# A change to a kernel

A Trainium2 kernel in raw Bass. Each change is traced through the code before it is run; then its result is given, and at the end why.

## The inputs

From the reference program:

~~~python
D_MODEL = 1024
BATCH = 1
SEQ = 256
DEPTH = 1
HEAD_DIM = 64
A_Q_HEADS = 8
A_KV_HEADS = 2
A_WINDOW = 128
B_GROUPS = ((128, 1), (512, 4), (2048, 16))
B_HEADS_PER_GROUP = 8
A_WIDTH = A_Q_HEADS * HEAD_DIM
B_WIDTH = B_HEADS_PER_GROUP * HEAD_DIM
N_BRANCHES = 2
N_BUCKETS = 32
MAX_DISTANCE = 1024
REL_HEADS = A_Q_HEADS + len(B_GROUPS) * B_HEADS_PER_GROUP
PROJ_SIZES = (A_WIDTH, A_KV_HEADS * HEAD_DIM, A_KV_HEADS * HEAD_DIM,
              len(B_GROUPS) * B_WIDTH, len(B_GROUPS) * B_WIDTH, len(B_GROUPS) * B_WIDTH,
              A_WIDTH, B_WIDTH, N_BRANCHES * D_MODEL)
IN_WIDTH = sum(PROJ_SIZES)
EPS = 1e-6
NEG_INF = -1e30
DEPTH_2 = 2
BRANCH_W = D_MODEL // 2
N_BRANCH = 3
NSA_HEADS = 8
NSA_GROUPS = 2
NSA_HPG = NSA_HEADS // NSA_GROUPS
NSA_DH = BRANCH_W // NSA_HEADS
NSA_KV = NSA_GROUPS * NSA_DH
CMP_BLOCK = 32
CMP_STRIDE = 16
CMP_HIDDEN = 2 * NSA_DH
SEL_BLOCK = 64
SEL_TOPK = 8
WINDOW = 512
Q_BLOCK = 128
RET_HEADS = 4
RET_DK = RET_DV // 2
def setup_inputs(seed=0):
    out = dict(first_inputs(seed))
    for name, value in second_inputs(seed + 1).items():
        if name != "x":
            out[name + "_2"] = value
    return out
def setup_inputs(seed=0):
    import zlib
    import numpy as np
    out = dict(_drawn_inputs(seed))
    spreads = {}
    factors = {'norm_gain': 8.0,
     'q_norm_a': 8.0,
     'k_norm_a': 8.0,
     'q_norm_b': 8.0,
     'k_norm_b': 8.0,
     'sink_a': 8.0,
     'b_merge': 8.0,
     'cmp_pe_k_2': 29.328,
     'ret_gn_2': 23.12,
     'conv_b_2': 162.706,
     'conv_ln_b_2': 51.696,
     'rel_table_2': 8.0,
     'norm_mix_2': 8.0,
     'cmp_w1_k_2': 8.0,
     'cmp_w2_k_2': 8.0,
     'cmp_pe_v_2': 8.0,
     'cmp_w1_v_2': 8.0,
     'cmp_w2_v_2': 8.0,
     'conv_w_2': 5.464,
     'conv_ln_g_2': 50.353,
     'norm_mlp_2': 8.0}
    for name, (base, spread) in spreads.items():
        noise = np.random.default_rng([zlib.crc32(name.encode()), seed]).standard_normal(out[name].shape)
        drawn = base * np.exp(spread * noise) if base else spread * noise
        out[name] = jnp.asarray(drawn.astype(out[name].dtype))
    for name, factor in factors.items():
        out[name] = (out[name] * factor).astype(out[name].dtype)
    return out
~~~

## The kernel

This version passes the check below. Parts that the changes do not touch are left out, as marked.

~~~python
from contextlib import ExitStack
import itertools
import numpy as np
import concourse.bass as bass
from concourse import mybir
F32 = mybir.dt.float32
F32R = mybir.dt.float32r
ALU = mybir.AluOpType
ACT = mybir.ActivationFunctionType
AX = mybir.AxisListType
P = 128
TOKENS, D = 256, 1024
NB = TOKENS // P
KC = D // P
HD = 64
H = 8
# ... lines 17 to 22 left out
LAYERS = 2
GROUPS = ((128, 1), (512, 4), (2048, 16))
N_CMP, CMP_STRIDE, CMP_LEN = 15, 16, 32
# ... lines 26 to 30 left out
A_BIAS, B_BIAS = 2 * 3 * P, 5 * P
# ... lines 32 to 38 left out
FIRST = 20
# ... lines 40 to 63 left out
LAYER_HALVES = halves_of(LAYER_PANELS, ())
N_HALVES = len(LAYER_HALVES)
BY_TRANSFER = [f"{p}/1" for p in LAYER_WIDE[2:]]
BY_COLUMNS = ("cb", "ca", "k4", "q", *[f"ff{i}" for i in range(FF_PANELS)])
# ... lines 68 to 85 left out
def make_plan(panels, slots):
    plan = {(p, s): [] for p in panels for s in range(KC)}
# ... lines 88 to 153 left out
    return sum(not last_half(h, p, halves) for h, p in halves[:i])
# ... lines 155 to 160 left out
    def __init__(self, names, buffers, before=None):
        self.before = before or [0] * buffers
# ... lines 163 to 168 left out
        self.after = count
        self.each = [c - b for c, b in zip(count, self.before)]
class Part:
    def __init__(self, tiles, panels, halves, high, names, l):
        self.turns = dict(tile=tiles, panel=panels, half=halves, high=high)
        self.halves = names
        self.l = l
    def turn(self, kind, name):
        t = self.turns[kind]
        b, before = t.at[name]
        return b, before if self.l is None else self.l * t.each[b] + before
# ... lines 180 to 182 left out
TILES_2 = Turns(LAYER_TILES, TILES, TILES_1.after)
PANELS_2 = Turns(LAYER_PANELS, 2, PANELS_1.after)
HALVES_2 = Turns([h for h, _ in LAYER_HALVES], SLOTS, HALVES_1.after)
HIGH_1 = Turns([h for h, _ in FIRST_HALVES], HI_SLOTS)
HIGH_2 = Turns([h for h, _ in LAYER_HALVES], HI_SLOTS, HIGH_1.after)
# ... lines 188 to 221 left out
LOW_OF_BRANCH = (AREA_2["yc"], AREA_2["brT_lo"], within("L", 0, 1024))
# ... lines 223 to 228 left out
def block_kernel(nc, a, out):
    ctx = ExitStack()
    with ctx:
# ... lines 232 to 240 left out
        hT = ctx.enter_context(nc.sbuf_tensor("hT", [P, 2, KC, TOKENS], F32R))
# ... lines 242 to 247 left out
        first = sb("first", FIRST)
# ... lines 249 to 255 left out
        panel = [ctx.enter_context(nc.psum_tensor(f"panel{i}", [P, 2, 512], F32)) for i in range(2)]
        heads_out = ctx.enter_context(nc.psum_tensor("heads_out", [P, 2, TOKENS], F32))
# ... lines 258 to 260 left out
        def backwards(start, n, step=1, end=TOEP):
            first = end - 1 - start
            last = first - (n - 1) * step
            return slice(first, last - 1 if last else None, -step)
# ... lines 265 to 318 left out
        x_high = sem("operand_high_part_ready")
# ... lines 320 to 322 left out
        half_loaded = [sem(f"half{i}_loaded") for i in range(SLOTS)]
        half_used = sem("half_used")
# ... lines 325 to 328 left out
        merged_high = sem("merged_high_part_ready")
# ... lines 330 to 402 left out
        def count(part, first_block, each, n):
            return n if part.l is None else part.l * each + (first_block + n)
        PER = dict(half_used=(len([1 for h, p in FIRST_HALVES if not last_half(h, p, FIRST_HALVES)]),
# ... lines 406 to 410 left out
        def wait_used(eng, part, name):
            p = dict(part.halves)[name]
            if p.startswith("cmpH"):
                wait_done(eng, tile_done, part, "tile", p)
            elif last_half(name, p, part.halves):
                wait_done(eng, panel_done, part, "panel", p)
            else:
                n = used_before(name, part.halves)
                eng.wait_ge(half_used, count(part, PER["half_used"][0], PER["half_used"][1], n + 1))
        def width_of(name):
            return 4 * 280 if name.startswith("vsg") else 4 * 256 if name.startswith("kava") else HALF
        def places(part, n):
            if n < len(part.halves):
                name = part.halves[n][0]
                slot, before = part.turn("half", name)
                return name, slot, before, part.turns["high"].at[name][0]
            name = LAYER_HALVES[n - len(part.halves)][0]
            slot, before = HALVES_2.at[name]
            if part.l is not None:
                before = part.l * HALVES_2.each[slot] + (HALVES_2.each[slot] + before)
            return name, slot, before, HIGH_2.at[name][0]
        def past_end(part, n):
            return part.l == LAYERS - 1 and n >= len(part.halves)
        def round_half(act, part, n):
            if past_end(part, n):
                return
            name, slot, before, hi = places(part, n)
            if n >= HI_SLOTS:
                wait_used(act, part, part.halves[n - HI_SLOTS][0])
            act.wait_ge(half_loaded[slot], before * 16 + 16)
            w = width_of(name)
            act.activation(ring_lo[:, SLOTS + hi, 0:w], ring[:, slot, 0:w], ACT.Copy).then_inc(high_ready, 1)
            if by_transfer(part, n):
                act.activation(ring_lo[:, slot, 0:w], ring[:, slot, 0:w], ACT.Copy, scale=-1.0).then_inc(negated, 1)
        def by_transfer(part, n):
            if part.l is None:
                return n >= len(part.halves) and LAYER_HALVES[n - len(part.halves)][0] in BY_TRANSFER
            return LAYER_HALVES[n % N_HALVES][0] in BY_TRANSFER
        def lows_by_vector(part, n):
            if part.l is None:
                return min(n + 1, len(FIRST_HALVES)) + sum(h not in BY_TRANSFER for h, _ in LAYER_HALVES[:max(0, n + 1 - len(FIRST_HALVES))])
            done = sum(h not in BY_TRANSFER for h, _ in LAYER_HALVES[:n + 1]) + sum(h not in BY_TRANSFER for h, _ in LAYER_HALVES[:max(0, n + 1 - N_HALVES)])
            return len(FIRST_HALVES) + part.l * len(BY_VECTOR) + done
        def index_of(part, half):
            return [h for h, _ in part.halves].index(half)
        def round_after(act, part, *used):
            for half in used:
                round_half(act, part, index_of(part, half) + HI_SLOTS)
        def low_half(g, part, n):
            if past_end(part, n):
                return
            name, slot, _, hi = places(part, n)
# ... lines 463 to 466 left out
            g.tensor_tensor(ring_lo[:, slot, 0:w], ring[:, slot, 0:w], ring_lo[:, SLOTS + hi, 0:w], ALU.subtract).then_inc(low_ready, 1)
        def x_columns():
            return one("mgt")[:, 0:KC * TOKENS].rearrange("p (k t) -> p k t", k=KC)
        def qa_parts(k):
            slot, hi = (part_1.turns[t].at[f"qa/{k // 4}"][0] for t in ("half", "high"))
            cs = slice(k % 4 * 512, (k % 4 + 1) * 512)
            return ring[:, slot, cs], ring_lo[:, SLOTS + hi, cs], ring_lo[:, slot, cs]
        def qa_count(k):
            return k - k // 4
        def next_ready(part, i, b):
            return (0 if part.l is None else 4 * (part.l + 1)) + 2 * i + b + 1
# ... lines 478 to 497 left out
        def wait_products(eng, part, u):
            q = u // 2
            if part.l is not None:
# ... lines 501 to 542 left out
        def _(sp):
            for n, (i, s, end) in enumerate(QA_CHUNKS):
                slot = part_1.turn("half", f"qa/{i}")[0]
                ready = half_loaded[slot] if end == 4 else qa_loaded[n - i]
                sp.dma_start(ring[:, slot, s * 512:end * 512], a["w_first"][i][:, s * 512:end * 512]).then_inc(ready, 16)
            def load_half(part, name, source):
                i = [h for h, _ in part.halves].index(name)
                slot = part.turn("half", name)[0]
                if i >= SLOTS:
                    wait_used(sp, part, part.halves[i - SLOTS][0])
# ... lines 553 to 612 left out
            for l in range(LAYERS):
# ... lines 614 to 620 left out
                if l == LAYERS - 1:
                    continue
# ... lines 623 to 630 left out
            for b in range(NB):
                for c, ready in enumerate((result_high, result_ready)):
                    cs = slice(c * 512, (c + 1) * 512)
                    sp.wait_ge(ready, b + 1)
# ... lines 635 to 637 left out
            for s in range(SLOTS):
                sp.wait_ge(half_loaded[s], 16 * (HALVES_2.after[s] + (LAYERS - 1) * HALVES_2.each[s]))
        @block.tensor
        def _(pe):
            def tile_for(part, name):
                b, before = part.turn("tile", name)
                if part.l is not None or before:
                    pe.wait_ge(tile_evicted[b], before)
                return tile[b], tile_done[b]
            def panel_for(part, name):
                b, before = part.turn("panel", name)
                if part.l is not None or before:
                    pe.wait_ge(panel_evicted[b], before * 2)
                return panel[b], panel_done[b]
            def wait_evicted(part, name):
                b, before = part.turn("tile", name)
                pe.wait_ge(tile_evicted[b], before + 1)
            def tile_after(part, name, names):
                for n in names:
                    if part.turn("tile", n)[0] != part.turn("tile", name)[0]:
                        wait_evicted(part, n)
                return tile_for(part, name)
            def wait_parts(part, name):
                if part.l is not None and name in BY_TRANSFER:
                    slot = part.turn("half", name)[0]
                    pe.wait_ge(low_added[slot], 16 * (part.l * len(TRANSFERS[slot]) + TRANSFERS[slot].index(name) + 1))
                else:
                    pe.wait_ge(low_ready, lows_by_vector(part, index_of(part, name)))
                return parts_of(part, name)
            def parts_of(part, name):
                return ring_lo[:, SLOTS + part.turn("high", name)[0], :], ring_lo[:, part.turn("half", name)[0], :]
            def both_parts(part, name):
# ... lines 670 to 682 stand in the diff
                                pe.matmul(ps[:, b, 0:width], t[:, 4 * i + k, b * P:(b + 1) * P], hi[:, k, :], start=(i == k == 0 and t is of[0]),
                                          stop=False)
                        def low_weights(k, b):
                            return pe.matmul(ps[:, b, 0:width], of[0][:, 4 * i + k, b * P:(b + 1) * P], lo[:, k, :], start=False,
                                             stop=(i == len(halves) - 1 and k == 3))
                        for quarter in range(4):
                            if quarter < 2:
                                for n in range(3):
                                    high_weights((3 * quarter + n) // 2, (3 * quarter + n) % 2)
                            elif quarter == 2:
                                for b in range(NB):
                                    high_weights(3, b)
                                wait_parts(part, half)
                                for b in range(NB):
                                    low_weights(0, b)
                            else:
                                for k in range(1, 4):
                                    for b in range(NB):
                                        mm = low_weights(k, b)
                                mm.then_inc(done if i == len(halves) - 1 else half_used, 1)
                            if plan:
                                for e in plan[name, 4 * i + quarter]:
                                    step(*e)
                            if 4 * i + quarter in after:
                                after[4 * i + quarter]()
                        continue
                    if by_block and i == len(halves) - 1:
                        wait_parts(part, half)
                        for b in range(NB):
                            for k in range(4):
                                high, low = (t[:, 4 * i + k, b * P:(b + 1) * P] for t in of)
                                pe.matmul(ps[:, b, 0:width], high, hi[:, k, :], start=False, stop=False)
                                pe.matmul(ps[:, b, 0:width], high, lo[:, k, :], start=False, stop=False)
                                mm = pe.matmul(ps[:, b, 0:width], low, hi[:, k, :], start=False, stop=(k == 3))
                            mm.then_inc(done if b else first_block_done, 1)
                        continue
            def columns_out(part, name):
                ps, done = panel_for(part, name)
                for i in range(2):
                    hi, lo = (w.rearrange("p (k n) -> p k n", k=KC) for w in wait_parts(part, f"{name}/{i}"))
                    for m in range(2):
                        cols, to = slice(m * P, (m + 1) * P), ps[:, i, m * TOKENS:(m + 1) * TOKENS]
                        for k in range(KC):
                            pe.matmul(to, hi[:, k, cols], hT_hi[:, k, :], start=(k == 0), stop=False)
                            pe.matmul(to, hi[:, k, cols], hT_lo[:, k, :], start=False, stop=False)
                            mm = pe.matmul(to, lo[:, k, cols], hT_hi[:, k, :], start=False, stop=(k == KC - 1))
                    mm.then_inc(half_used if i == 0 else done, 1)
            def wide_columns_out(part, i, groups=1, before_last=None, after={}):
                n = KC // groups
                for group in range(groups):
                    if group:
                        before_last()
                    for j in range(2):
                        name = f"ff{i}{j}"
                        if group == 0:
                            ps, done = panel_for(part, name)
                        else:
                            b, _ = part.turn("panel", name)
                            ps, done = panel[b], panel_done[b]
                        hi, lo = (w.rearrange("p (k n) -> p k n", k=KC) for w in wait_parts(part, f"ff{i}/{j}"))
                        for m in range(2):
                            cols = slice(m * P, (m + 1) * P)
                            chunks = range(n * group, n * group + n)
                            for k in chunks:
                                pe.matmul(ps[:, m, :].rearrange("p (s t) -> p s t", s=2), hi[:, k, cols], hT[:, :, k, :], start=(k == 0),
                                          stop=(k == KC - 1), skip_group_check=True)
                            for k in chunks:
                                mm = pe.matmul(ps[:, m, 0:TOKENS], lo[:, k, cols], hT_hi[:, k, :], start=False, stop=(k == KC - 1),
                                               skip_group_check=True)
                            if group == 0 and 2 * j + m in after:
                                after[2 * j + m]()
                        if group == groups - 1:
                            mm.then_inc(done, 1)
            def turn(part, name, source, n=4, rows=P):
                ps, done = tile_for(part, name)
                for i in range(n):
                    mm = pe.transpose(ps[0:rows, i * P:(i + 1) * P], source(i), ident[:, :])
                mm.then_inc(done, 1)
            def turn_columns(part, name, rows, i, ready, base):
                pe.wait_ge(ready, base + (i + 1))
                for b in range(NB):
                    turn(part, f"{name}{b}{i}", lambda c: rows[:, b, (4 * i + c) * P:(4 * i + c + 1) * P])
            def columns_ready(part, name, i):
                for b in range(NB):
# ... lines 767 to 773 stand in the diff
                pe.wait_ge(h_ready, next_ready(part, i, b))
                turn(part, f"n{b}{i}", lambda c: tok[:, b, (4 * i + c) * P:(4 * i + c + 1) * P])
            def turn_next_at(part, i, at):
                return {at + b: lambda b=b: turn_next(part, i, b) for b in range(NB)}
            def operand_ready(part, name):
                for b in range(NB):
                    for i in range(2):
                        wait_evicted(part, f"{name}{b}{i}")
            of_h = (hT_hi, hT_lo)
            two_halves = lambda n: [f"{n}/0", f"{n}/1"]
            part = part_1
            pe.wait_ge(zeros_ready, 1)
            zeros = parts(AREA_1["L"], 2048, P + 512)
            for _ in range(WARM):
                pe.matmul(heads_out[:, :, :].rearrange("p c t -> p (c t)"), zeros[:, 0:P], zeros[:, P:P + 512], start=True, stop=True)
            def first_panel_products():
                ps, done = panel_for(part, "qa")
                def low_weights(k):
# ... lines 792 to 795 left out
                    for b in range(NB):
                        mm = pe.matmul(ps[:, b, :], hT_hi[:, k, b * P:(b + 1) * P], qa_parts(k)[2], start=False, stop=(k == KC - 1))
                    if k == 3:
                        mm.then_inc(half_used, 1)
                    elif k == KC - 1:
                        mm.then_inc(done, 1)
# ... lines 802 to 821 left out
            for n, p in enumerate(FIRST_PANELS[:10]):
                between = {3: lambda: turn_heads(0)} if p == "qb0" else {}
                if p == "qa":
                    first_panel_products()
                    continue
                if p == "qb0":
                    pe.wait_ge(ident_loaded, 16)
                rows_out(part, p, of_h, two_halves(p), 256 if p == "kava" else 512, after=between)
# ... lines 830 to 839 left out
            def scores_first(p, g):
                pair = units[2 * p:2 * p + 2]
                outs = [tile_for(part, score_tile(unit, g)) for unit in pair]
                mm = [None, None]
                for b in range(NB):
                    bs, to = slice(b * P, (b + 1) * P), slice(b * TOKENS, (b + 1) * TOKENS)
                    if pair[0][0] == "A":
                        for i, (_, h, _) in enumerate(pair):
                            r, c = head_rows(h)
                            mm[i] = pe.matmul(outs[i][0][:, to], qaT[r, c, bs], kaT[r, :], start=True, stop=True)
                    elif g == 0:
                        for i, (_, h, _) in enumerate(pair):
                            r, c = slice(HD * (h % 2), HD * (h % 2) + HD), h // 2
                            mm[i] = pe.matmul(outs[i][0][:, to], qbT[r, 0, c, bs], kbT[r, 0, c, :], start=True, stop=True)
                    else:
                        for j, group in enumerate((2, 1)):
                            s = b * TOKENS + j * P
                            for i, (_, h, _) in enumerate(pair):
                                r, c = slice(HD * (h % 2), HD * (h % 2) + HD), h // 2
                                mm[i] = pe.matmul(outs[i][0][:, s:s + P], qbT[r, group, c, bs], kbT[r, group, c, bs], start=True, stop=True)
                for i in range(2):
                    mm[i].then_inc(outs[i][1], 1)
            units = units_first()
            def open_group(p, each, base):
                if p % each:
                    return
                if base or p:
                    pe.wait_ge(group_evicted, base + p // each)
# ... lines 868 to 896 left out
            def outputs_first(p):
# ... lines 898 to 909 left out
                PT = one("PT").rearrange("p (s g b k t) -> p s g b k t", s=2, g=2, b=2, k=2)
                kind, _, n = pair[0]
                for k in range(2):
                    for i, (_, h, _) in enumerate(pair):
                        val = va[:, k, HD * i:HD * i + HD] if kind == "A" else vb[:, 0, k, h * HD:(h + 1) * HD]
                        mm = pe.matmul(heads_out[HD * i:HD * i + HD, p % 2, :], val, PT[:, i, 0, :, k, :],
                                       start=(k == 0 and p % PAIRS_FIRST == 0), stop=(n == 1 and k == 1), skip_group_check=True)
                        if n == 1 and k == 1:
                            mm.then_inc(group_done if p % PAIRS_FIRST == PAIRS_FIRST - 1 else pv_done, 1)
                if n == 1:
                    return
                for k in range(2):
                    for b in range(NB):
                        for i, (_, h, _) in enumerate(pair):
                            val = vb[:, 2 - k, b, h * HD:(h + 1) * HD]
                            mm = pe.matmul(heads_out[HD * i:HD * i + HD, p % 2, b * P:(b + 1) * P], val, PT[:, i, 1, b, k, :],
                                           start=False, stop=(k == 1), skip_group_check=True)
                            if k == b == 1:
                                mm.then_inc(group_done if p % PAIRS_FIRST == PAIRS_FIRST - 1 else pv_done, 1)
            for p in FIRST_WIDE:
                rows_out(part, p, of_h, two_halves(p), 512, FIRST_PLAN, step_first)
            for t in range(2):
                pe.wait_ge(y_low, 2 * t + 2)
                for c in range(2 - t):
                    rows_out(part, f"br{t}{c}", first_branch_parts(t), [f"br{t}{c}/0"])
            project_merged(part, "br11", first_branch_parts(1), turn_next_at(part_1, 0, 4), 0)
# ... lines 936 to 942 stand in the diff
                for b in range(NB):
                    mm = pe.matmul(ps[:, b * P:(b + 1) * P], rstd[:, b:b + 1].broadcast_to([P, P]), ident[:, :], start=True, stop=True)
                mm.then_inc(done, 1)
                for p in ("cb", "ca", "k4", "q"):
                    columns_out(part, p)
                rows_out(part, "vsg", of_h, two_halves("vsg"), 280)
                staged = tok[:, :, :].rearrange("p b (s n) -> p b s n", s=2)
                qT = two("qT").rearrange("p (c t) -> p c t", c=4)
                kT = two("kT").rearrange("p (i t) -> p i t", i=2)
                vsw = two("vsw").rearrange("p (b n) -> p b n", b=2)
                rT = two("rT").rearrange("p (c t) -> p c t", c=4)
                PR = two("PR").rearrange("p (h n) -> p h n", h=RET_H)
                PcT = two("PcT").rearrange("p (s q) -> p s q", s=4)
                Pc = two("Pc").rearrange("p (s n) -> p s n", s=4)
                acc = two("acc").rearrange("p (c t) -> p c t", c=4)
                units = units_layer()
                def compress(i):
                    name, half = (("cmpHk", "w1k"), ("cmpHv", "w1v"))[i]
                    ps, done = tile_for(part, name)
                    pe.wait_ge(blocks_ready, l + 1)
                    w = both_parts(part, half)
                    blk = parts(AREA_2["blk_parts"], 960 * i, 960).rearrange("p (j n) -> p j n", j=16)
                    to = ps[0:4 * N_CMP, 0:2 * P].rearrange("p (s n) -> p s n", s=2)
                    for j in range(16):
                        mm = pe.matmul(to, blk[:, j, :], w[:, :, j * P:(j + 1) * P], start=(j == 0), stop=(j == 15))
                    mm.then_inc(done, 1)
                def fold_hidden(i):
                    ps, done = tile_for(part, ("cmpFk", "cmpFv")[i])
# ... lines 971 to 973 left out
                    pe.matmul(ps[:, 0:2 * N_CMP], hid[:, P:2 * P], fold[0:4 * N_CMP, :], start=False, stop=True).then_inc(done, 1)
                def compress_2():
                    ps, done = tile_for(part, "cmp2")
# ... lines 977 to 979 left out
                    for g in range(2):
                        mm = pe.matmul(ps[:, 64 + g * HD:64 + (g + 1) * HD], hgv[:, g, :], pars("w2v"), start=True, stop=True)
                    mm.then_inc(done, 1)
                def compressed_scores():
                    ps, done = tile_after(part, "cmpS", ["cmp2"])
                    for b in range(NB):
                        for c in range(4):
                            s = (b * 4 + c) * 2 * N_CMP
                            mm = pe.matmul(ps[:, s:s + 2 * N_CMP], qT[:, c, b * P:(b + 1) * P], two("kcmpT")[:, 0:2 * N_CMP],
                                           start=True, stop=True)
                    mm.then_inc(done, 1)
                def compressed_out(i):
# ... lines 992 to 994 left out
                    of = two("PcT").rearrange("p (b j q) -> p j b q", b=2, j=2)[:, i]
                    for e in range(2):
                        mm = pe.matmul(heads_out[:, e, :], vblk[:, e, :], of, start=False, stop=True, skip_group_check=True)
                    mm.then_inc(group_done, 2)
                def ret_scores(h):
# ... lines 1000 to 1004 left out
                    for (ps, done), r in zip(outs, rows):
                        pe.matmul(ps[:, TOKENS:TOKENS + P], rT[r, 2 + h // 2, P:TOKENS], rT[r, h // 2, P:TOKENS],
                                  start=True, stop=True).then_inc(done, 1)
                def retention_out(b):
                    vr = two("vr").rearrange("p (b n) -> p b n", b=2)
                    ps, done = tile_for(part, f"Or{b}")
# ... lines 1011 to 1015 left out
                    for h in range(RET_H):
                        hv = slice(h * P, (h + 1) * P)
                        mm = pe.matmul(ps[:, hv], PR[:, h, b * P:(b + 1) * P], vr[:, 0, hv], start=True, stop=(b == 0))
                        if b:
                            mm = pe.matmul(ps[:, hv], PR[:, h, TOKENS:TOKENS + P], vr[:, 1, hv], start=False, stop=True)
                    mm.then_inc(done, 1)
                def outputs_layer(p):
# ... lines 1023 to 1029 left out
                    PT = two("PT").rearrange("p (s j) -> p s j", s=2)
# ... lines 1031 to 1097 left out
                for p in LAYER_WIDE:
                    rows_out(part, p, of_h, two_halves(p), 512, LAYER_PLAN, step_layer)
                pe.wait_ge(y_low, l * 2 + (4 + 2))
                for i in range(3):
# ... lines 1102 to 1106 left out
                    for c in range(1 if i == 2 else 2):
                        rows_out(part, f"br{i}{c}", branch_parts(i), [f"br{i}{c}/0"])
# ... lines 1109 to 1113 left out
                columns_ready(part, "z", 0)
                wide_columns_out(part, 0, 2, lambda: columns_ready(part, "z", 1), {b: lambda b=b: turn_last(b) for b in range(NB)})
                for i in range(1, FF_PANELS):
                    wide_columns_out(part, i)
                for c in range(2):
                    rows_out(part, f"down{c}", hidden_parts(), [f"down{c}/{i}" for i in range(FF_PANELS)],
                             ready=lambda i: pe.wait_ge(squared, l * 8 + (i + 1)),
                             after=turn_next_at(part, 0, 8) if c == 1 and l < LAYERS - 1 else {},
                             by_block=c == 1 and l == LAYERS - 1)
        @block.scalar
        def _(act):
            def row_squares(b, n):
                return act.activation(tok[:, b, :], x[:, b, :], ACT.Square, accum_out=ss[:, b:b + 1]).then_inc(squares, 1)
            def evict_next(part, i, b):
                ps = tile_of(act, part, f"n{b}{i}")
                act.activation(hT_hi[:, 4 * i:4 * i + 4, b * P:(b + 1) * P], ps[:, :].rearrange("p (c t) -> p c t", c=4),
                               ACT.Copy).then_inc(x_high, 1)
            def finish_next(part):
                for b in range(NB):
                    act.wait_ge(h_ready, next_ready(part, 1, b))
                    if b:
                        act.wait_ge(squares, 2 + 4 * (0 if part.l is None else part.l + 1) + b)
# ... lines 1136 to 1138 left out
            act.dma_start(first[:, :], a["first"]).then_inc(loaded, 16)
# ... lines 1140 to 1144 left out
            for k in range(KC):
# ... lines 1146 to 1148 left out
                act.activation(hT_hi[:, k, :], x_columns()[:, k, :], ACT.Identity, scale=first[:, k:k + 1]).then_inc(columns_high, 1)
                for n, (i, s, end) in enumerate(QA_CHUNKS):
                    if 4 * i + s == k:
                        act.wait_ge(half_loaded[part.turn("half", f"qa/{i}")[0]] if end == 4 else qa_loaded[n - i], 16)
# ... lines 1153 to 1161 left out
            def evict_heads(n):
                p = NORMED[n]
                col = 8 + gain[p]
                for b in range(NB):
# ... lines 1166 to 1171 left out
                    else:
                        g = int(p[2]) if len(p) == 3 else 0
                        region = "qaT" if p == "qa" else p[0:2] + "T"
                        base = AREA_1[region][0] + g * 1024
                        to = area[:, base:base + 1024].rearrange("p (c t) -> p c t", c=4)[:, :, b * P:(b + 1) * P]
                        src = ps[:, :].rearrange("p (c t) -> p c t", c=4)
                    act.activation(to, src, ACT.Identity, scale=first[:, col:col + 1])\
# ... lines 1179 to 1197 left out
            def step_first(e, u, g=0):
# ... lines 1199 to 1207 left out
                elif e == "T":
                    kind, h, n = units[u]
                    PT = one("PT").rearrange("p (s g j) -> p s g j", s=2, g=2)[:, u % 2]
# ... lines 1211 to 1265 left out
            def evict_merged(part, i):
                for b in range(NB):
                    ps = tile_of(act, part, f"m{b}{i}")
                    if part.l is None:
                        to, of = sorted_columns(hT_hi, i, b), ps[:, :].rearrange("p (c i s) -> p c i s", c=4, s=2)
                    else:
                        to, of = hT_hi[:, 4 * i:4 * i + 4, b * P:(b + 1) * P], ps[:, :].rearrange("p (c t) -> p c t", c=4)
                    act.activation(to, of, ACT.Copy, scale=0.5).then_inc(merged_high, 1)
# ... lines 1274 to 1277 left out
            round_after(act, part, "wo0/0", "wo0/1", "wo1/0")
# ... lines 1279 to 1282 left out
            for l in range(LAYERS):
                part = layer(l)
                tz = two("tz").rearrange("p (b n) -> p b n", b=2)
                round_after(act, part, "gr/0")
                ps = panel_of(act, part, "gr")
# ... lines 1288 to 1290 left out
                round_after(act, part, "gr/1", "cb/0")
# ... lines 1292 to 1311 left out
                def step_layer(e, u, g=0):
# ... lines 1313 to 1325 left out
                    elif e == "T":
                        kind, h, _ = units[u]
                        PT = two("PT").rearrange("p (s j) -> p s j", s=2)[:, u % 2]
# ... lines 1329 to 1406 left out
                round_after(act, part, "wo0/0", "wo0/1", "wo1/0")
# ... lines 1408 to 1458 left out
        def _(v):
# ... lines 1460 to 1466 left out
            for c in (8, 10):
                e = v.tensor_scalar(first[:, c:c + 1], first[:, c:c + 1], HD ** -0.5, None, ALU.mult)
            e.then_inc(cw_ready, 1)
            lows = [0]
            def lows_to(part, half):
                until = index_of(part, half) + HI_SLOTS + 1
                for n in range(lows[0], until):
                    low_half(v, part, n)
                lows[0] = until
# ... lines 1476 to 1486 left out
            def outputs_low_first(i):
                v.wait_ge(y_high, i + 1)
                hi, lo = (t[:, 2 * (i % 2):2 * (i % 2) + 2, :] for t in first_branch_parts(i // 2))
                v.tensor_tensor(lo, outputs_of_first(i).rearrange("p (c t) -> p c t", c=2), hi, ALU.subtract).then_inc(y_low, 1)
# ... lines 1491 to 1503 left out
            def low_tile(part, name, i, b, scale):
                ps = tile_of(v, part, f"{name}{b}{i}")
                ks, bs = slice(4 * i, 4 * i + 4), slice(b * P, (b + 1) * P)
                if part.l is None:
                    lo, of, hi = sorted_columns(hT_lo, i, b), ps[:, :].rearrange("p (c i s) -> p c i s", c=4, s=2), sorted_columns(hT_hi, i, b)
                else:
                    lo, of, hi = hT_lo[:, ks, bs], ps[:, :].rearrange("p (c t) -> p c t", c=4), hT_hi[:, ks, bs]
                v.scalar_tensor_tensor(lo, of, scale, hi, ALU.mult, ALU.subtract).then_inc(tile_sem(part, f"{name}{b}{i}"), 1)
            def merged_low(part, i, base):
                for b in range(NB):
                    v.wait_ge(merged_high, base + (2 * i + b + 1))
                    low_tile(part, "m", i, b, 0.5)
            for k in range(KC):
                v.wait_ge(columns_high, k + 1)
                v.scalar_tensor_tensor(hT_lo[:, k, :], x_columns()[:, k, :], first[:, k:k + 1], hT_hi[:, k, :], ALU.mult, ALU.subtract)\
# ... lines 1519 to 1537 left out
            def logits_group(u, g):
# ... lines 1539 to 1548 left out
                for b in range(NB):
                    init = first[:, 12 + h:13 + h] if kind == "A" else low
# ... lines 1551 to 1561 left out
                if kind == "A":
                    v.drain()
                    r = v.tensor_scalar(sinks[:, :, u:u + 1], negmax[:, :, u:u + 1], first[:, 12 + h:13 + h], None, ALU.add)
# ... lines 1565 to 1577 left out
            def first_panel_out(n, p):
                if n < len(NORMED):
# ... lines 1580 to 1586 left out
                    if n == 0:
                        lows_to(part, "qa/1")
# ... lines 1589 to 1632 left out
            for n, p in enumerate(FIRST_PANELS[:17]):
                for s in range(KC):
                    if s == 2 and n >= 1:
                        lows_to(part, f"{FIRST_PANELS[n - 1]}/1")
                    elif s == 6:
                        lows_to(part, f"{p}/0")
# ... lines 1639 to 1648 left out
            def merge(part, branches, mgt, base, last_branch=None):
                for i in range(branches):
                    for c in range(2):
                        ps = panel_of(v, part, f"br{i}{c}")
                        cs = slice(c * 512, (c + 1) * 512)
                        for b in range(NB):
                            g = mgt[:, 2 * i + c, b, :]
                            if i == 0:
                                v.scalar_tensor_tensor(tok[:, b, cs], g, 1.0, ps[:, b, :], ALU.add, ALU.mult)\
                                 .then_inc(panel_sem(part, f"br{i}{c}"), 1)
                            else:
                                v.scalar_tensor_tensor(g, g, 1.0, ps[:, b, :], ALU.add, ALU.mult)\
                                 .then_inc(panel_sem(part, f"br{i}{c}"), 1)
                        if i:
                            v.drain()
                            for b in range(NB):
                                g = mgt[:, 2 * i + c, b, :]
# ... lines 1666 to 1675 stand in the diff
                for b in range(NB):
                    if scale is None:
                        v.tensor_tensor(x[:, b, cs], x[:, b, cs], ps[:, b, :], ALU.add).then_inc(panel_sem(part, name), 1)
                    else:
                        v.scalar_tensor_tensor(x[:, b, cs], ps[:, b, :], scale[:, b:b + 1], x[:, b, cs], ALU.mult, ALU.add)\
                         .then_inc(panel_sem(part, name), 1)
                    if split:
                        v.drain()
                        gain_columns(part, c, b)
                    if ready:
                        v.drain().then_inc(ready, 1)
                v.drain().then_inc(x_updated, 1)
            def gain_columns(part, c, b):
                cs = slice(c * 512, (c + 1) * 512)
                v.tensor_tensor(tok[:, b, cs], x[:, b, cs], two("gain")[:, cs], ALU.mult).then_inc(h_ready, 1)
            def next_low(part, c):
                bd = 1 if part.l is None else part.l + 2
                for b in range(NB):
                    v.wait_ge(x_high, 4 * (bd - 1) + 2 * c + b + 1)
# ... lines 1695 to 1698 left out
            def finish():
                last = layer(LAYERS - 1)
# ... lines 1701 to 1705 left out
                buffer = panel[last.turn("panel", "down1")[0]]
                for b in range(NB):
                    if b == 0:
                        v.wait_ge(first_block_done, 1)
                    else:
                        panel_of(v, last, "down1")
# ... lines 1712 to 1718 left out
            def next_columns(part, name, c, scale=None):
                add_columns(part, name, c, scale, split=c == 1)
                if c == 0:
                    v.wait_ge(gain_loaded, 16 * (1 if part.l is None else part.l + 2))
                    for b in range(NB):
                        gain_columns(part, 0, b)
            lows_to(part, "mg3/1")
            v.wait_ge(merge_tanh, NB * 4)
            merge(part, 2, one("mgt").rearrange("p (c b n) -> p c b n", c=4, b=2), 0)
            lows_to(part, "wo0/0")
            v.wait_ge(x_again, 16)
            next_columns(part, "wo0", 0)
            lows_to(part, "wo0/1")
            next_low(part, 0)
            lows_to(part, "wo1/0")
            next_columns(part, "wo1", 1)
            next_low(part, 1)
            lows_to(part, "wo1/1")
# ... lines 1737 to 1744 left out
            for l in range(LAYERS):
# ... lines 1746 to 1754 left out
                lows_to(part, "gr/0")
                sgr = two("sgr").rearrange("p (b n) -> p b n", b=2)
                tz = two("tz").rearrange("p (b n) -> p b n", b=2)
                ps = panel_of(v, part, "gr")
                for b in range(NB):
                    v.wait_ge(gr_tanh, l * 2 + (b + 1))
                    v.scalar_tensor_tensor(sgr[:, b, :], tz[:, b, :], 1.0, ps[:, b, :], ALU.add, ALU.mult)\
                     .then_inc(panel_sem(part, "gr"), 1)
                lows_to(part, "gr/1")
# ... lines 1764 to 1767 left out
                lows_to(part, "cb/0")
# ... lines 1769 to 1774 left out
                lows_to(part, "cb/1")
# ... lines 1776 to 1779 left out
                lows_to(part, "ca/0")
# ... lines 1781 to 1796 left out
                lows_to(part, "ca/1")
                taps(0, 4)
                lows_to(part, "k4/0")
# ... lines 1800 to 1811 left out
                lows_to(part, "k4/1")
# ... lines 1813 to 1815 left out
                for i in range(2):
                    for g in range(2):
                        lo = kcP[:, i, g, :].rearrange("p (n j s) -> p j n s", j=8, s=2)
                        for half in range(2):
                            src = lo[:, :, half:half + N_CMP, 0]
                            e = v.tensor_tensor(blk[:, i, 8 * half:8 * half + 8, g * N_CMP:(g + 1) * N_CMP], src,
                                                pe_[:, i, 8 * half:8 * half + 8].unsqueeze(2).broadcast_to([P, 8, N_CMP]), ALU.add)
# ... lines 1823 to 1828 left out
                lows_to(part, "q/0")
# ... lines 1830 to 1834 left out
                lows_to(part, "q/1")
                taps(4, EARLY_TAPS)
                lows_to(part, "vsg/0")
# ... lines 1838 to 1840 left out
                PR = two("PR").rearrange("p (h n) -> p h n", h=RET_H)
# ... lines 1842 to 1950 left out
                def step_layer(e, u, g=0):
# ... lines 1952 to 1954 left out
                    elif e == "h":
                        v.wait_ge(y_high, l * 2 + (4 + u + 1))
                        hi, lo = (t[:, 2 * u:2 * u + 2, :] for t in branch_parts(0))
                        v.scalar_tensor_tensor(lo, heads_out[:, :, :], 0.5, hi, ALU.mult, ALU.subtract).then_inc(y_low, 1)
# ... lines 1959 to 1974 left out
                    elif e == "oR":
                        for b in range(NB):
                            ps = tile_of(v, part, f"oR{b}")
                            hi, lo = branch_parts(1)
                            bs = slice(b * P, (b + 1) * P)
                            v.tensor_tensor(hi[:, :, bs], ps[:, :].rearrange("p (c t) -> p c t", c=4),
                                            lnh[:, 2, :].unsqueeze(2).broadcast_to([P, 4, P]), ALU.mult)
                            v.drain()
                            for c in range(4):
                                r = v.scalar_tensor_tensor(lo[:, c, bs], ps[:, c * P:(c + 1) * P], lnh[:, 2, c:c + 1], hi[:, c, bs],
# ... lines 1985 to 2004 left out
                for i, p in enumerate(LAYER_WIDE):
                    for s in range(KC):
                        if (p, s) in lows_at:
                            lows_to(part, lows_at[p, s])
# ... lines 2009 to 2019 left out
                lows_to(part, "mg5/1")
                def conv_branch():
# ... lines 2022 to 2024 left out
                    hi, lo = parts(AREA_2["brT"], 2048, 1024), parts(LOW_OF_BRANCH[2], 0, 1024)
                    v.tensor_copy(hi, two("z"))
                    v.drain()
                    v.tensor_tensor(lo, two("z"), hi, ALU.subtract).then_inc(branch_ready, 1)
                merge(part, 3, two("mgt").rearrange("p (i b n) -> p i b n", i=6, b=2), l * 4 + 4, conv_branch)
                lows_to(part, "wo0/0")
                add_columns(part, "wo0", 0)
                lows_to(part, "wo0/1")
                for b in range(NB):
                    operand_parts(part, "z", b, 0, pars("mlp"))
                lows_to(part, "wo1/0")
                add_columns(part, "wo1", 1, ready=z_ready)
# ... lines 2037 to 2046 left out
                lows_to(part, "wo1/1")
                hi, lo = hidden_parts()
                sq = two("sq").rearrange("p (s b n) -> p s b n", s=2, b=2)
                def squares_low(i):
                    ks = slice(4 * i, 4 * i + 4)
                    v.wait_ge(squares_high, l * 8 + (i + 1))
                    v.tensor_tensor(lo[:, ks, :], sq[:, i % 2].rearrange("p b (k t) -> p (b k) t", k=2), hi[:, ks, :],
# ... lines 2054 to 2059 left out
                for i in range(FF_PANELS):
                    add_cross(i, 0)
                    lows_to(part, f"ff{i}/0")
# ... lines 2063 to 2067 left out
                    lows_to(part, f"ff{i}/1")
# ... lines 2069 to 2072 left out
                for i in range(FF_PANELS - 1):
                    lows_to(part, f"down0/{i}")
                update = next_columns if l < LAYERS - 1 else add_columns
                update(part, "down0", 0, rstd_sq)
                for i in (FF_PANELS - 1, FF_PANELS, FF_PANELS + 1):
                    lows_to(part, f"down{i // FF_PANELS}/{i % FF_PANELS}")
                if l < LAYERS - 1:
                    next_low(part, 0)
                for i in range(2, FF_PANELS - 1):
                    lows_to(part, f"down1/{i}")
                if l == LAYERS - 1:
                    finish()
                    continue
                update(part, "down1", 1, rstd_sq)
                next_low(part, 1)
                lows_to(part, f"down1/{FF_PANELS - 1}")
        @block.gpsimd
        def _(g):
            def inverse_root(to, of, scale, out_sem, shape_power):
                g.sem_inc(taken, 1)
                g.tensor_scalar(to, of, scale, EPS, ALU.mult, ALU.add).then_inc(pool_step, 1)
# ... lines 2094 to 2111 left out
            def add_low(l, names):
                for half in names:
                    slot = HALVES_2.at[half][0]
                    i = index_of(layer(l), half)
                    w = width_of(half)
                    g.wait_ge(negated, l * len(BY_TRANSFER) + BY_TRANSFER.index(half) + 1)
# ... lines 2118 to 2161 left out
def bias_tables(rel_bias, rel_table):
# ... lines 2163 to 2168 left out
    def tiles(others, reach, dilation, first):
# ... lines 2170 to 2175 left out
    first = np.stack(tiles((1, 0, -1), P, 1, 0), 2).reshape(2, H // 2, P, 3 * P).transpose(1, 2, 0, 3).reshape(H // 2, P, A_BIAS)
# ... lines 2177 to 2187 left out
def rope_table():
    half = HD // 2
# ... lines 2190 to 2203 left out
def pack(inputs):
# ... lines 2205 to 2219 left out
    halves = {p: chunks(c) for p, c in cols.items()}
    w_first = np.stack([pad_half(halves[p][int(n.split("/")[1])]) for n, p in FIRST_HALVES])
    w_layers, par = [], []
    for l in range(LAYERS):
# ... lines 2224 to 2244 left out
        halves = {p: column_chunks(c) if p in BY_COLUMNS else chunks(c) for p, c in cols.items()}
# ... lines 2246 to 2262 left out
    return dict(
        x=f["x"][0], x_columns=x_sorted.T.reshape(KC, P, TOKENS).transpose(1, 0, 2), w_first=w_first, w_layers=np.stack(w_layers), par=np.stack(par),
        first=np.concatenate([by_partition(f["norm_gain"][0]), gains, np.tile(f["sink_a"][0:1], (P, 1))], 1),
# ... lines 2266 to 2281 left out
~~~

## The check

Each version is built for the chip and then run in the instruction-level simulator with its race detector on. The run must end, and the outputs must be finite and agree with the reference within bounds. A version can fail by a data race, a semaphore race, a deadlock, NaN or inf, wrong values, a read of memory that it has not written, or a refusal by the build. The simulator fills memory that was never written with NaN and refuses most reads of bytes that still belong to an earlier tile. The race detector takes semaphore waits and drains, with what follows from them, as order. Queue order serves between TensorE's matmuls and transposes, except in the row-tile case below; on another engine it does not order a compute instruction's write after an earlier compute instruction's read, whatever the distance. It also counts as data races, when nothing orders them, two engines on one PSUM bank and 32-partition quadrant, reads included; two matmuls from different row tiles of one tiling mode into one bank and quadrant; and two Pool instructions in which different Q7 cores both read or both write the same 16 partitions, the cores being counted from each operand's start partition. A wait on an engine's compute instruction covers its earlier compute instructions. Most reads of SBUF or PSUM bytes last written under another tensor's name are refused, padding included.

## Change 1, to the kernel above

~~~diff
--- before.py
+++ after.py
@@ -670,13 +670,37 @@
                 wait_parts(part, name)
                 low, high = part.turn("half", name)[0], SLOTS + part.turn("high", name)[0]
                 return ring_lo[:, low:high + 1:high - low, :]
-            def rows_out(part, name, of, halves, width=512, plan=None, step=None, ready=None, after={}, by_block=False):
+            def rows_out(part, name, of, halves, width=512, plan=None, step=None, ready=None, after={}, by_block=False, fresh=None):
                 ps, done = panel_for(part, name)
                 for i, half in enumerate(halves):
                     if ready:
                         ready(i)
                     pe.wait_ge(high_ready, count(part, len(FIRST_HALVES), N_HALVES, index_of(part, half) + 1))
                     hi, lo = (w[:, 0:4 * width].rearrange("p (k n) -> p k n", k=4) for w in parts_of(part, half))
+                    if fresh:
+                        def block_products(t, w, b, first=False, last=False):
+                            for k in range(4):
+                                mm = pe.matmul(ps[:, b, 0:width], t[:, 4 * i + k, b * P:(b + 1) * P], w[:, k, :], start=(first and i == k == 0),
+                                               stop=(last and k == 3 and i == len(halves) - 1))
+                            return mm
+                        def hook(n):
+                            if 4 * i + n in after:
+                                after[4 * i + n]()
+                        high_in, low_in = fresh
+                        for b in range(NB):
+                            high_in(i, b)
+                            block_products(of[0], hi, b, first=True)
+                        hook(0)
+                        for b in range(NB):
+                            low_in(i, b)
+                            block_products(of[1], hi, b)
+                            hook(b + 1)
+                        wait_parts(part, half)
+                        for b in range(NB):
+                            mm = block_products(of[0], lo, b, last=True)
+                        mm.then_inc(done if i == len(halves) - 1 else half_used, 1)
+                        hook(3)
+                        continue
                     if not (by_block and i == len(halves) - 1):
                         def high_weights(k, b):
                             for t in of:
@@ -767,7 +791,12 @@
                     wait_evicted(part, f"{name}{b}{i}")
             def project_merged(part, branch, of, last_chunk, base):
                 rows_out(part, branch, of, [f"{branch}/0"], after={2: lambda: turn_columns(part, "m", tok, 0, merged, base)})
-                rows_out(part, "wo0", of_h, two_halves("wo0"), ready=lambda i: columns_ready(part, "m", i),
+                def high_in(i, b):
+                    pe.wait_ge(merged_high, base + 2 * i + (NB if part.l is None else b + 1))
+                def low_in(i, b):
+                    for t in range(NB) if part.l is None else (b,):
+                        wait_evicted(part, f"m{t}{i}")
+                rows_out(part, "wo0", of_h, two_halves("wo0"), fresh=(high_in, low_in),
                          after={2: lambda: turn_columns(part, "m", tok, 1, merged, base)})
                 rows_out(part, "wo1", of_h, two_halves("wo1"), after=last_chunk)
             def turn_next(part, i, b):
@@ -936,7 +965,8 @@
             for l in range(LAYERS):
                 part = layer(l)
                 previous = layer(l - 1) if l else part_1
-                rows_out(part, "gr", of_h, two_halves("gr"), ready=lambda i: columns_ready(previous, "n", i),
+                rows_out(part, "gr", of_h, two_halves("gr"),
+                         fresh=(lambda i, b: pe.wait_ge(x_high, next_ready(previous, i, b)), lambda i, b: wait_evicted(previous, f"n{b}{i}")),
                          after=turn_next_at(previous, 1, 1))
                 ps, done = tile_for(part, "rs")
                 pe.wait_ge(rstd_ready, l * 2 + 2)
@@ -1666,10 +1696,13 @@
                                 e = v.tensor_tensor(tok[:, b, cs], tok[:, b, cs], g, ALU.add)
                             if i == branches - 1:
                                 e.then_inc(merged, 1)
+                                lows_to(part, f"br{i}0/0" if c else f"br{i - 1}1/0")
                                 merged_low(part, c, base)
-                        lows_to(part, f"br{i}{c}/0")
+                        if (i, c) < (branches - 2, 1):
+                            lows_to(part, f"br{i}{c}/0")
                     if i == 0 and last_branch:
                         last_branch()
+                lows_to(part, f"br{branches - 1}1/0")
             def add_columns(part, name, c, scale=None, split=False, ready=None):
                 ps = panel_of(v, part, name)
                 cs = slice(c * 512, (c + 1) * 512)
~~~

### Trace

1. Hunks in order.
 - `rows_out` gains `fresh`. A new path orders the work as high operand products per block, `hook(0)`, low operand products with `hook(b+1)`, `wait_parts`, then low weight products. It touches the two banks of `panel[...]`, `hT_hi`, `hT_lo` and `ring_lo`.
 - `project_merged` drops `ready=columns_ready` for `wo0`. It now waits on `merged_high` and on tile evictions.
 - The `gr` call drops `columns_ready` and waits on `x_high` and then on evictions.
 - `merge` on the Vector engine moves some `lows_to` calls.

2. PSUM flags of the new path. `start=(first and i == k == 0)` is true once per `b`, on the first matmul of that block. Block `b` is `ps[:, b, 0:width]`, and a row of 512 fp32 is one 2 KiB bank, so the two blocks have separate zero regions. The second block's start cannot clear the first block's bits. `stop` falls on `last and k == 3` of the last half, once per block. Products: hi·hi, lo·hi and hi·lo, four chunks each, the same three terms as before. The sums are complete.

3. Completion of the panel. `mm.then_inc(done ...)` sits on block 1's last matmul. Matmuls complete in program order (the Trainium skill, TensorE), so block 0 is finished too. One increment per half, as before.

4. Hooks. `wo0` has `after={2: ...}`: at i=0, `hook(2)` fires after b=1's low products. At i=1 the keys are 4 to 7, none present. `gr` has keys 1 and 2, which fire after b=0 and b=1. No hook is lost. `low_in(0, 0)` comes before `hook(1)`: does it need anything from that hook? It waits for `n00`, evicted by `next_low(part, 0)`, which the Vector engine runs before `next_columns("wo1", 1)`. No cycle.

5. Moved `lows_to`, first part (branches=2). The passing code ran `merged_low(0)` before `lows_to("br10/0")`, and `merged_low(0)` needs the hook in `br11`, which stands behind `wait_parts("br11/0")`. So `lows_to("br01/0")` had to cover br11/0, and `HI_SLOTS` is at least 2. Take 2.
 - (0,0): `lows_to("br00/0")` gives the low of br10/0.
 - (0,1): `(0, 1) < (0, 1)` is false, so nothing.
 - (1,0): br10 is evicted, `lows_to("br01/0")` gives br11/0, then `merged_low(0)`.
 - (1,1): `lows_to("br10/0")` gives wo0/0, then `merged_low(1)`, whose transposes are issued at `hook(2)` before `wait_parts("wo0/0")`.
 - Tail: `lows_to("br11/0")` gives wo0/1, needed only after.
 Each low exists before its consumer blocks.

6. Same for a layer (branches=3). (0,0), (0,1), (1,0) run; `br10/0` gives br20/0. At (2,0), `lows_to("br11/0")` gives br21/0 before `merged_low(0)`. At (2,1), `br20/0` gives wo0/0. The tail gives wo0/1. No deadlock is visible here.

7. `gr` counts. `next_ready(part_1, i, b)` is 2i+b+1: 1, 2, 3, 4. For previous layer 0 it is 4+2i+b+1. The Vector engine's own wait is `4 * (bd - 1) + 2 * c + b + 1` with bd=1 or l+2, the same numbers. `evict_next` raises `x_high` once per block after writing `hT_hi`. The high read is ordered; the low read follows `wait_evicted(previous, ...)`.

8. `wo0` counts, first part. `base` is 0 in `project_merged(part, "br11", ..., 0)`. `evict_merged` raises `merged_high` once per `b`, so four per part. `high_in` waits 0+2i+NB: 2, then 4. Sorted columns mix both blocks, and waiting for both covers that. `low_in` waits for both evictions. Sound.

9. `wo0` counts, layers. What is `base` there? The call is left out, but the same `base` also enters `turn_columns(part, "m", tok, 0, merged, base)`, which waits `merged >= base + 1`. In `merge`, `e.then_inc(merged, 1)` stands outside the `for b` loop, so `merged` rises by 2 per part: 2 after the first part, 3 after layer 0's c=0. With the passing code's transposes of m00 in layer 0 waiting for `base + 1`, any base above 2 would never be met, since c=1 needs the br21 panel that follows. A base below 2 would let the transposes run early. So `base` is 2l+2.

10. `merged_high` is counted by four per part; the Vector engine passes `l * 4 + 4` to `merge` for it. In layer 0 the needed values are 5, 6 for i=0 and 7, 8 for i=1. `high_in` waits 2+0+1=3 and 4 for i=0, and 5 and 6 for i=1. After the first part the semaphore already stands at 4. Both i=0 waits pass at once. In layer 1 base is 4: waits 5, 6 against the needed 9, 10, while the semaphore already stands at 8.

11. Does another wait order the read? Between the m00/m10 transposes in br21's hook and `block_products(of[0], hi, b, first=True)` there are the panel wait (an older panel's eviction) and `high_ready` for wo0/0. TensorE order says nothing about ScalarE's `act.activation(to, of, ACT.Copy, scale=0.5)` into `hT_hi[:, 0:4, ...]`. The `high_ready` wait would cover it only if ScalarE rounds wo0/0 after `evict_merged(part, 0)`; those lines are left out. Besides the load of wo0/0 itself, that rounding needs only an earlier half's use, available before m00 exists. For i=1 it would also have to round wo0/1 after `evict_merged(part, 1)`. `low_in` comes after the high read, too late to cover it.

12. Consequence. TensorE reads `hT_hi` chunks 0 to 3 while ScalarE still has to write the merged operand. The bytes are initialised under the same name with the older operand, so neither NaN nor a foreign tile is met. An unordered read and write is what the detector names; wrong values would follow as well.

13. Weighing. Flags, hooks, `lows_to` order and `gr` close. The `merged_high` wait in layers uses the base of `merged`, two per part, for a semaphore that counts four. The forecast is a data race on `hT_hi` in layer 0's `wo0`, with the unseen ScalarE order as the only doubt.

Verdict before the run: it fails with a data race (chance of passing: 10 in 100).

### Result

The version failed with a data race.

~~~text
RaceCondition: Single-core race (core 0)
WRITE(hT) without proper synchronization with prior op READ(hT) which is PE instruction #2585, but this WRITE is only synchronized with PE instructions through #2574.
Prior Instruction I-3592 :  PE Matmult wait:S[merged_high_part_ready]>=3 out=[dt.float32@panel1_set:[[1024, 128], [1, 512]]] in=[dt.float32r@ring_parts_49_set+12288:[[18432, 128], [1, 512]], dt.float32r@hT_set:[[4096, 128], [1, 128]]] start_tensor_calc=True stop_tensor_calc=False tile_size=(128, 128) tile_position=(0, 0) 
Current Instruction I-8044 : ACT Activation wait:S[tile1_done]>=44 out=[dt.float32r@hT_set:[[4096, 128], [256, 4], [1, 128]]] in=[dt.float32@tile1_set:[[512, 128], [1, 512]], 0, 0.5, 0] func=ActivationFunctionType.Copy  update:S[merged_high_part_ready]++1
~~~

## Trying a fix

Steps 10 and 11 found this. The prior PE read #2585 of `hT` waits `merged_high_part_ready` >= 3, already met at 4; the ScalarE Copy, I-8044, is ordered only after PE #2574. `high_in` must count four per part, not add the `merged` base.

~~~diff
--- before.py
+++ after.py
@@ -793,5 +793,5 @@
                 rows_out(part, branch, of, [f"{branch}/0"], after={2: lambda: turn_columns(part, "m", tok, 0, merged, base)})
                 def high_in(i, b):
-                    pe.wait_ge(merged_high, base + 2 * i + (NB if part.l is None else b + 1))
+                    pe.wait_ge(merged_high, next_ready(part, i, NB - 1 if part.l is None else b))
                 def low_in(i, b):
                     for t in range(NB) if part.l is None else (b,):
~~~

`next_ready` gives 5 to 8 in layer 0 and 9 to 12 in layer 1, while the first part keeps 2 and 4. Each wait now meets its own block's Copy. The longer waits could expose a deadlock, but both transposes of a chunk are issued before its products, and the second chunk's come at `hook(2)`. The `gr` counts already agree; left-out ScalarE order is the remaining doubt. Chance of passing: 86 in 100.

The patched version passed the check.

The run confirms that the patched waits order every high operand read of `wo0` after its ScalarE Copy; the patched version was not run on a chip. The patch cures the fault and keeps every hunk: layers still wait block by block, and the first part keeps 2 and 4. The moved `lows_to` calls and the `gr` waits passed only together with it, so none is proven alone. The printed lines show no second place to mend.

## Why change 1 failed

The deciding rule comes from the code: a threshold must be in the units of its own semaphore. The Trainium skill (architecture overview) says engines synchronize only through semaphores, so a chip can multiply the stale operand too (not run). Before the change, `ready=lambda i: columns_ready(part, "m", i)` ran before each half's products, and its `wait_evicted(part, f"{name}{b}{i}")` covered both blocks.

The trace in hindsight. Steps 9 and 10 decided it, and the message's threshold confirms their base for layer 0. Step 9 inferred `base` although the call is left out; the patched version no longer uses it for `merged_high`, but `turn_columns` still waits on `merged` with it, so the pass agrees with step 9's value there. Step 5 took `HI_SLOTS` as 2 where only "at least 2" follows, and the message speaks against 2: the high weights start at element 12288 of a row of 18432, which at 2048 elements a half is slot 6 of nine, so `SLOTS` is at most 6 and `HI_SLOTS` at least 3. The halves that step 5 and step 6 name for each `lows_to` are then too early by at least one; each low still exists before its consumer, so their conclusion stands. Step 11 left open whether ScalarE's rounding of wo0/0 orders the read; the result settles that it does not. The patched version keeps the moved `lows_to` calls, the flags, the hooks and the `gr` waits, so its pass bears out the conclusions of steps 2 to 8 in the simulator, taken together, though not that value of `HI_SLOTS`.

To carry over. When a wait is moved to another semaphore but keeps the old base, recount how often each semaphore rises per part, and test the threshold against the value already left by the earlier part and in the second layer.
